# A change to a kernel

A Trainium2 kernel in Tile. Each change is traced through the code before it is run; then its result is given, and at the end why.

## The inputs

From the reference program:

~~~python
D_MODEL = 1024
BATCH = 1
SEQ = 512
DEPTH = 1
D_MIX = D_MODEL
HEAD_SIZE = 64
RWKV_DIM = D_MIX // 2
RWKV_HEADS = RWKV_DIM // HEAD_SIZE
POOL_DIM = D_MIX - RWKV_DIM
POOL_WINDOWS = (2, 4, 8, 16)
POOL_GROUPS = len(POOL_WINDOWS)
POOL_GROUP_DIM = POOL_DIM // POOL_GROUPS
DECAY_LORA = max(32, int(round(1.8 * D_MODEL ** 0.5 / 32)) * 32)
AAA_LORA = max(32, int(round(1.8 * D_MODEL ** 0.5 / 32)) * 32)
GATE_LORA = max(32, int(round(0.6 * D_MODEL ** 0.8 / 32)) * 32)
N_DIR = 2
RWKV_IN = 3 * RWKV_DIM + N_DIR * DECAY_LORA + N_DIR * AAA_LORA + GATE_LORA
D_IN = RWKV_IN + POOL_DIM
RWKV_SPLITS = (RWKV_DIM, 2 * RWKV_DIM, 3 * RWKV_DIM,
               3 * RWKV_DIM + N_DIR * DECAY_LORA,
               3 * RWKV_DIM + N_DIR * DECAY_LORA + N_DIR * AAA_LORA)
GN_EPS = 64e-5
RMS_EPS = 1e-5
N_KEYS = 128
N_EXPERTS = N_KEYS * N_KEYS
PEER_HEADS = 8
PEER_TOPK = 16
PEER_QDIM = 256
PEER_KHALF = PEER_QDIM // 2
PEER_BLOCK = 128
DEPTH_2 = 2
CHUNK = 64
def setup_inputs(seed=0):
    out = dict(first_inputs(seed))
    for name, value in second_inputs(seed + 1).items():
        if name != "x":
            out[name + "_2"] = value
    return out
def setup_inputs(seed=0):
    import zlib
    import numpy as np
    out = dict(_drawn_inputs(seed))
    spreads = {}
    factors = {'mem_norm_2': 8.0,
     'gla_gate_b_2': 3.506,
     'gla_out_norm_2': 13.565,
     'mem_qk_norm_2': 8.0,
     'conv_b_2': 2.848}
    for name, (base, spread) in spreads.items():
        noise = np.random.default_rng([zlib.crc32(name.encode()), seed]).standard_normal(out[name].shape)
        drawn = base * np.exp(spread * noise) if base else spread * noise
        out[name] = __import__('jax').numpy.asarray(drawn.astype(out[name].dtype))
    for name, factor in factors.items():
        out[name] = (out[name] * factor).astype(out[name].dtype)
    return out
~~~

## The kernel

This version passes the check below. Parts that the changes do not touch are left out, as marked.

~~~python
from contextlib import ExitStack
import math
import numpy as np
import concourse.bass as bass
import concourse.tile as tile
from concourse import mybir
F32 = mybir.dt.float32
F32R = mybir.dt.float32r
BF16 = mybir.dt.bfloat16
U32 = mybir.dt.uint32
AF = mybir.ActivationFunctionType
ALU = mybir.AluOpType
# ... lines 13 to 15 left out
S = 512
NT = 4
# ... lines 18 to 29 left out
        self.parts, self.at, self.n = [], {}, 0
# ... lines 31 to 36 left out
        self.at[name] = self.n
# ... lines 38 to 40 left out
def layout1(i):
# ... lines 42 to 75 left out
    lv = np.zeros((64, 2, 64), f)
# ... lines 77 to 81 left out
    c["mlv"] = np.tile(lv.reshape(64, 128), (2, 1))
# ... lines 83 to 91 left out
    at, n, parts = {}, 0, []
    for k, v in c.items():
        at[k] = (n, v.shape[1])
# ... lines 95 to 100 left out
def mm3(nc, out, l, r, start, stop):
    nc.tensor.matmul(out=out, lhsT=l[0], rhs=r[0], start=start, stop=False)
    nc.tensor.matmul(out=out, lhsT=l[0], rhs=r[1], start=False, stop=False)
    nc.tensor.matmul(out=out, lhsT=l[1], rhs=r[0], start=False, stop=stop)
def split(nc, hi, lo, src, eng=None):
    nc.scalar.activation(out=hi, in_=src, func=AF.Copy)
    (eng or nc.vector).tensor_tensor(out=lo, in0=src, in1=hi.bitcast(F32), op=ALU.subtract)
def rsqrt(nc, pool, m):
    V = nc.vector
# ... lines 110 to 112 left out
    V.reciprocal(out=r, in_=r)
    V.tensor_tensor(out=t, in0=m, in1=r, op=ALU.mult)
    V.scalar_tensor_tensor(out=t, in0=t, scalar=-0.5, in1=r, op0=ALU.mult, op1=ALU.mult)
    V.scalar_tensor_tensor(out=t, in0=t, scalar=1.5, in1=r, op0=ALU.add, op1=ALU.mult)
# ... lines 117 to 133 left out
def norm_hT(g, w_row, eps, hT, ps, tag, src=None, side="left", tiles=range(4)):
    nc, tc = g.nc, g.tc
    rt = dict(side=side, reuse_waits="tile")
    with tc.tile_pool(name="nrmw", bufs=1, **rt) as pw, tc.tile_pool(name="nrm", bufs=2, **rt) as p, \
            tc.tile_pool(name="nrms", bufs=4, **rt) as small:
        xs = {}
        wbc = pw.tile([128, D], F32, name="wbc")
        for n, tb in enumerate(tiles if src is not None else ()):
# ... lines 142 to 145 left out
        if src is None:
            nc.sync.dma_start(out=wbc, in_=w_row.partition_broadcast(128))
        for tb in tiles:
            xt = g.x[:, tb] if src is None else xs[tb]
            xn = p.tile([128, D], F32, tag="xn", name="xn", bufs=2 if src is None else 4)
            norm_rows(g, xt, wbc, eps, xn, small)
            transpose_split(g, xn, hT, tb, ps, tag)
def load_split(g, pool, src, shape, tag, eng=None, rawtag="raw", dma=None):
    nc = g.nc
    raw = pool.tile(shape, F32, tag=rawtag, name="raw")
    (dma or nc.sync).dma_start(out=raw, in_=src)
    hi = pool.tile(shape, F32R, tag=tag + "h", name=tag + "h")
    lo = pool.tile(shape, F32R, tag=tag + "l", name=tag + "l")
    split(nc, hi, lo, raw, eng)
# ... lines 160 to 167 left out
def scratch(g, dp):
# ... lines 169 to 172 left out
    g.yg = dp.tile([4, 4, 128, S], F32, name="yg")
    g.scr = dp.tile([2, 3, 2, 2, 8, 4160], F32, name="scr")
def mixer(g, I):
    nc, tc = g.nc, g.tc
    V, A, G = nc.vector, nc.scalar, nc.gpsimd
    es = ExitStack()
    with es:
        w = Ctx()
        kp = es.enter_context(tc.tile_pool(name="m_keep", bufs=1))
        w.p = es.enter_context(tc.tile_pool(name="w_p", bufs=2))
# ... lines 183 to 192 stand in the diff
        w.WC = [kp.tile([128, 2, 8], F32, name=f"WC{j}") for j in range(4)]
        w.ps = es.enter_context(tc.tile_pool(name="w_ps", bufs=2, space=PSUM))
        w.it = "i"
        mid = es.enter_context(ExitStack())
        with ExitStack() as tmp, tc.tile_pool(name="m_h", bufs=1, side="right") as hp, tc.tile_pool(name="m_w", bufs=WINB, side="right") as wp, \
                tc.tile_pool(name="m_ps", bufs=2, space=PSUM) as pm, tc.tile_pool(name="w_pt", bufs=1, space=PSUM) as w.pt, \
                tc.tile_pool(name="w_pi", bufs=2, space=PSUM) as w.pi, tc.tile_pool(name="w_pr", bufs=1, space=PSUM) as w.pr:
# ... lines 200 to 203 left out
            pvt = kp.tile([128, nv], F32, name="pvt")
            nc.sync.dma_start(out=pvt, in_=I["pv1"])
            at, ca = g.at["pv1"], g.at["cst1"]
            def col(name, j=0, rows=slice(0, 128)):
# ... lines 208 to 214 left out
            c0 = kp.tile([128, 16], F32, name="c0")
            V.tensor_tensor(out=c0, in0=pvt[:, at["mu0"]:at["mu0"] + 16], in1=pvt[:, at["mu1"]:at["mu1"] + 16], op=ALU.add)
            V.tensor_scalar(out=c0, in0=c0, scalar1=-1.0, scalar2=1.0, op0=ALU.mult, op1=ALU.add)
            w.oka = kp.tile([128, 4], F32, name="oka")
            V.tensor_scalar(out=w.oka, in0=pvt[:, at["k_a"]:at["k_a"] + 4], scalar1=-1.0, scalar2=1.0, op0=ALU.mult, op1=ALU.add)
            w.half = kp.tile([128, 17], F32, name="half")
            for q, n in enumerate(("w00", "w01", "a00", "a01")):
                V.tensor_scalar(out=w.half[:, 4 * q:4 * q + 4], in0=pvt[:, at[n]:at[n] + 4], scalar1=0.5, scalar2=None, op0=ALU.mult)
            G.memset(w.half[:, 16:17], 0.5)
            w.oz = kp.tile([128, S], BF16, name="oz")
            G.memset(w.oz, 1.0)
            G.memset(w.oz[:, ::64], 0.0)
            w.i = mid.enter_context(tc.tile_pool(name="w_i", bufs=1, reuse_waits="tile"))
            w.rk = tmp.enter_context(tc.tile_pool(name="w_rk", bufs=1, reuse_waits="tile"))
            w.e = tmp.enter_context(tc.tile_pool(name="w_e", bufs=1, reuse_waits="tile"))
            w.wdT = w.rk.tile([128, S], F32, name="wdT")
            w.adT = w.rk.tile([128, S], F32, name="adT")
            w.msc = const(kp, "msc", [128, 128])
# ... lines 233 to 236 left out
            with tc.tile_pool(name="m_t", bufs=1, side="right") as tp:
                gd = []
                for b in ORDER:
# ... lines 240 to 250 left out
                    for half in range(2):
                        hi = wp.tile([128, 4 * m], F32R, tag="wih", name="wih")
                        lo = wp.tile([128, 4 * m], F32R, tag="wil", name="wil")
                        raw = wp.tile([128, 4 * m], F32, tag="wir", name="wir", bufs=RAWB)
# ... lines 255 to 307 left out
                    else:
# ... lines 309 to 323 left out
                        a, _ = ca["rc"]
# ... lines 325 to 333 left out
                        nc.sync.dma_start(out=g.yg[0, i], in_=yf)
                    if b == TERMS_AT[0]:
                        Ps = [wkv_terms(g, w, 0)]
                        run(wkv_scores(g, w, Ps[0]))
                        run(wkv_inverse(g, w, Ps[0]))
                    if b == TERMS_AT[1]:
                        Ps.append(wkv_terms(g, w, 1))
                        run(wkv_scores(g, w, Ps[1]))
                        run(wkv_inverse(g, w, Ps[1]))
# ... lines 343 to 345 left out
                    if b == 15:
                        for i in range(4):
# ... lines 348 to 350 left out
                            p = pm.tile([128, S], F32, tag="mm", name="pmm")
                            nc.tensor.matmul(out=p, lhsT=gu[0], rhs=gd[0], start=True, stop=False)
                            nc.tensor.matmul(out=p, lhsT=gu[1], rhs=gd[1], start=False, stop=True)
                            yf = tp.tile([128, S], F32, tag="sh", name="yf", bufs=2)
                            A.activation(out=yf, in_=p, func=AF.Copy)
                            nc.sync.dma_start(out=g.yg[1, i], in_=yf)
        rt = dict(side="right", reuse_waits="tile")
# ... lines 358 to 367 stand in the diff
        w.y = res.enter_context(tc.tile_pool(name="w_y", bufs=1, **rt))
        w.g = res.enter_context(tc.tile_pool(name="w_g", bufs=1, **rt))
# ... lines 370 to 434 stand in the diff
        g.hT = tuple(xp.tile([128, KD, S], F32R, name=f"hT{q}") for q in "hl")
        for tb in range(NT):
            nc.sync.dma_start(out=g.x[:, tb], in_=I["x"][tb * 128:(tb + 1) * 128, :])
            for half in range(2):
                xs = g.x[:, tb, half * 512:(half + 1) * 512]
                V.tensor_tensor(out=xs, in0=acc[half, tb], in1=xs, op=ALU.add)
def run(steps):
    for _ in steps:
        pass
# ... lines 444 to 447 left out
    nc.scalar.activation(out=r, in_=m, func=AF.Abs_reciprocal_sqrt)
    nc.vector.tensor_tensor(out=t, in0=m, in1=r, op=ALU.mult)
    nc.vector.scalar_tensor_tensor(out=t, in0=t, scalar=-0.5, in1=r, op0=ALU.mult, op1=ALU.mult)
    nc.vector.scalar_tensor_tensor(out=r, in0=t, scalar=1.5, in1=r, op0=ALU.add, op1=ALU.mult)
ORDER = list(range(20))
TERMS_AT = (6, 9, 12, 15)
# ... lines 454 to 460 stand in the diff
    nc = g.nc
    V, A = nc.vector, nc.scalar
    m = w.e.tile([128, 2, S], F32, tag="u", name="m")
    t = w.e.tile([128, 2, S], F32, tag="W", name="t")
    for jj in range(2):
        j = 2 * h + jj
        V.tensor_scalar(out=kk[:, jj], in0=kt[:, jj], scalar1=w.col("k_k", j), scalar2=None, op0=ALU.mult)
        sq = t[:, jj]
        A.activation(out=sq, in_=kk[:, jj], func=AF.Square)
        p = w.ps.tile([128, S], F32, tag="p", name="p")
        nc.tensor.matmul(out=p, lhsT=w.bo, rhs=sq, start=True, stop=True)
        V.tensor_scalar(out=m[:, jj], in0=p, scalar1=1e-24, scalar2=None, op0=ALU.max)
    r = w.e.tile([128, 2, S], F32, tag="y0", name="r")
    rsqrt_wide(g, m, r, t)
    V.tensor_tensor(out=kk, in0=kk, in1=r, op=ALU.mult)
    for jj in range(2):
        nc.sync.dma_start(out=g.rkk[2 * h + jj, :, 2], in_=kk[:, jj])
def wkv_set(g, w, j, pool, apool):
    P = Ctx()
    P.j, P.WC = j, w.WC[j]
    P.sc = pool.tile([128, 2, 8, 2, 128], F32, tag="sc", name="sc")
    P.BN = pool.tile([128, 2, 8, 128], F32, tag="BN", name="BN")
    P.TT = pool.tile([128, 2, 8, 64], F32, tag="TT", name="TT")
    P.AR = [apool.tile([128, 8, 128], F32, tag=f"AR{d}", name="AR") for d in range(2)]
    return P
def wkv_load(g, w, j, pool, apool):
    P = wkv_set(g, w, j, pool, apool)
    for d in range(2):
        g.nc.sync.dma_start(out=P.AR[d].rearrange("p c t -> p (c t)"), in_=g.spill[j - 2, d, 0])
        for e in range(2):
            q = slice(64 * e, 64 * e + 64)
            g.nc.sync.dma_start(out=w.BK[d][q, :, e], in_=g.spill[j - 2, d, 1, q].rearrange("p (c a t) -> p c a t", c=8, a=2))
    return P
def wkv_terms(g, w, j, spill=None):
    nc = g.nc
    V, A, G = nc.vector, nc.scalar, nc.gpsimd
    tp, ps, col = w.e, w.pt, w.col
    P = None if spill is not None else wkv_set(g, w, j, w.p, w.a)
# ... lines 499 to 513 left out
        V.tensor_scalar(out=sg[:, d], in0=sg[:, d], scalar1=0.5, scalar2=0.5, op0=ALU.mult, op1=ALU.add)
    y0 = tp.tile([128, 2, S], F32, tag="y0", name="y0")
    u = tp.tile([128, 2, S], F32, tag="u", name="u")
    A.activation(out=y0, in_=sg, func=AF.Exp, scale=-CE)
    A.activation(out=u, in_=sg, func=AF.Tanh, scale=0.5 * CE)
    W = tp.tile([128, 2, S], F32, tag="W", name="W")
# ... lines 520 to 523 left out
        V.scalar_tensor_tensor(out=v, in0=y, scalar=1.0, in1=v, op0=ALU.add, op1=ALU.mult)
        V.scalar_tensor_tensor(out=v, in0=v, scalar=-1.0, in1=y, op0=ALU.add, op1=ALU.add)
        V.scalar_tensor_tensor(out=v, in0=y, scalar=1.0, in1=v, op0=ALU.add, op1=ALU.mult)
        V.scalar_tensor_tensor(out=y, in0=v, scalar=-0.5, in1=y, op0=ALU.mult, op1=ALU.add)
        V.tensor_tensor_scan(out=v, data0=w.oz, data1=sg[:, d], initial=0.0, op0=ALU.mult, op1=ALU.add)
        G.tensor_copy(out=w1[:, d, ::64], in_=y0[:, d, ::64])
        G.memset(y0[:, d, ::64], 0.0)
        V.tensor_tensor_scan(out=W[:, d], data0=y, data1=w1[:, d], initial=0.0, op0=ALU.mult, op1=ALU.add)
    A.activation(out=u, in_=u, func=AF.Exp, scale=CE)
    A.activation(out=a, in_=a, func=AF.Identity, scale=0.5, bias=w.half[:, 16:17])
    kd, bT = sg, a
    for d in range(2):
        A.activation(out=kd[:, d], in_=a[:, d], func=AF.Identity, scale=col("k_a", j), bias=w.oka[:, j:j + 1])
        G.tensor_tensor(out=kd[:, d], in0=k[d], in1=kd[:, d], op=ALU.mult)
        G.tensor_tensor(out=bT[:, d], in0=kk[d], in1=a[:, d], op=ALU.mult)
    for d in range(2):
        V.tensor_tensor(out=y0[:, d], in0=W[:, d], in1=u[:, d], op=ALU.mult)
        V.scalar_tensor_tensor(out=y0[:, d], in0=y0[:, d], scalar=2.0, in1=u[:, d], op0=ALU.subtract, op1=ALU.mult, reverse0=True)
    G.tensor_copy(out=w.WC[j], in_=W[:, :, 63::64])
    for d in range(2):
        AR = P.AR[d] if P else tp.tile([128, 8, 128], F32, tag="ARs", name="AR")
        BK = w.BK[d]
        k3, W3, y3, kd3, b3 = chunks(kk[d]), chunks(W[:, d]), chunks(y0[:, d]), chunks(kd[:, d]), chunks(bT[:, d])
        V.scalar_tensor_tensor(out=AR[:, :, 1:64], in0=k3[:, :, 1:], scalar=-1.0, in1=W3[:, :, 0:63], op0=ALU.mult, op1=ALU.mult)
        V.tensor_scalar(out=AR[:, :, 0], in0=k3[:, :, 0], scalar1=-1.0, scalar2=None, op0=ALU.mult)
# ... lines 549 to 552 left out
        (G if d else V).tensor_tensor(out=AR[:, :, 64:128], in0=chunks(r[d]), in1=W3, op=ALU.mult)
# ... lines 554 to 559 left out
    G.tensor_tensor(out=s, in0=kd[:, 0], in1=kd[:, 1, ::-1], op=ALU.add)
    V.scalar_tensor_tensor(out=s, in0=r[0], scalar=col("r_k", j), in1=s, op0=ALU.mult, op1=ALU.mult)
    p = ps.tile([128, S], F32, tag="t", name="p")
    nc.tensor.matmul(out=p, lhsT=w.bo, rhs=s, start=True, stop=True)
    A.activation(out=s, in_=p, func=AF.Copy)
# ... lines 565 to 568 left out
    V, A = nc.vector, nc.scalar
# ... lines 570 to 585 left out
def wkv_inverse(g, w, P):
    nc = g.nc
    V, A, G = nc.vector, nc.scalar, nc.gpsimd
    ps, ip = w.pi, w.i
    E = [slice(0, 64), slice(64, 128)]
# ... lines 591 to 604 left out
    T0 = ip.tile([128, 2, 8, 64], F32, tag="T0", name="T0")
    pr = T0[:, 0].rearrange("p a b -> p (a b)")
    q2 = T0[:, 1, 0]
# ... lines 608 to 610 left out
    V.tensor_copy(out=bT[:, :, 1, 0], in_=bX[:, :, 0, 1])
    for t in (2, 3):
        w3 = pr[:, 0:4 * t * t].rearrange("p (b c k) -> p b c k", b=4, c=t)
        V.tensor_tensor(out=w3, in0=bX[:, :, 0:t, t][:, :, None, :].to_broadcast([128, 4, t, t]),
                        in1=bT[:, :, 0:t, 0:t].rearrange("p b k c -> p b c k"), op=ALU.mult)
        V.tensor_reduce(out=bT[:, :, t, 0:t], in_=w3, axis=AX.X, op=ALU.add)
    for h in (4, 8):
        nb, n3, lo, hi = 8 // h, [128, h, h, h], slice(0, h), slice(h, 2 * h)
# ... lines 619 to 621 left out
        for b in range(nb):
            V.tensor_tensor(out=w4[:, b], in0=bX[:, b, lo, hi].rearrange("p k s -> p s k")[:, :, None, :].to_broadcast(n3),
                            in1=bT[:, b, lo, lo].rearrange("p k c -> p c k")[:, None].to_broadcast(n3), op=ALU.mult)
        V.tensor_reduce(out=q2[:, 0:nb * h * h], in_=pr[:, 0:nb * h * h * h].rearrange("p (x k) -> p x k", k=h), axis=AX.X, op=ALU.add)
        for b in range(nb):
            V.tensor_tensor(out=w4[:, b], in0=bT[:, b, hi, hi][:, :, None, :].to_broadcast(n3),
                            in1=p3[:, b].rearrange("p k c -> p c k")[:, None].to_broadcast(n3), op=ALU.mult)
        for b in range(nb):
            V.tensor_reduce(out=bT[:, b, hi, lo], in_=w4[:, b], axis=AX.X, op=ALU.add)
    Tt = X
    G.tensor_copy(out=Tt, in_=Tb.rearrange("p s t -> p t s"))
    TT = P.TT
    for src, dr, dst in ((Tb, ts, T0), (Tt, tts, TT)):
        nc.sync.dma_start(out=diag(dr), in_=src)
        for d in range(2):
# ... lines 637 to 667 stand in the diff
    pc, j = w.pc, P.j
    E = [slice(0, 64), slice(64, 128)]
    P.oT = w.g.tile([128, S], F32, tag="oT", name="oT", bufs=2)
    po = Z = None
    def carry(out, e, nxt, i):
        for d in range(2):
            V.scalar_tensor_tensor(out=out[:, d], in0=nxt[e][0][E[e], 2, d], scalar=P.WC[E[e], d, i:i + 1],
                                   in1=nxt[e][2][E[e], d], op0=ALU.mult, op1=ALU.add)
    late = None
    def second():
        i, z, po = late
        for e, q in enumerate(E):
            for d in range(2):
                nc.tensor.matmul(out=po[q, d, i % 4], lhsT=z[:, e, d], rhs=P.sc[:, d, i, e, 64:128],
                                 start=False, stop=(i % 4 == 3 and d == 1))
        if i == 3:
            A.activation(out=P.oT[:, 0:256], in_=po[:, 0], func=AF.Copy)
            A.activation(out=P.oT[:, :255:-1].rearrange("p (c t) -> p c t", c=4), in_=po[:, 1], func=AF.Copy)
        elif i == 7:
            f = P.oT[:, 256:512].rearrange("p (c t) -> p c t", c=4)
            b = P.oT[:, 255::-1].rearrange("p (c t) -> p c t", c=4)
            V.tensor_tensor(out=f, in0=po[:, 0], in1=f, op=ALU.add)
            V.tensor_tensor(out=b, in0=po[:, 1], in1=b, op=ALU.add)
    for i in range(8):
        if i % ZC == 0:
            Z = w.z.tile([128, ZC, 2, 2, 64], F32, tag=f"Z{j % 2}", name="Z")
            for e in range(2):
                for d in range(2):
                    nc.sync.dma_start(out=Z[E[1 - e], :, e, d], in_=g.vnat[d, i * 64:(i + ZC) * 64, (2 * j + e) * 64:(2 * j + e + 1) * 64]
                                      .rearrange("(c t) f -> t c f", c=ZC))
                if i == 0:
                    G.memset(Z[E[e], 0, e], 0.0)
                else:
                    carry(Z[E[e], 0, e], e, nxt, i - 1)
# ... lines 702 to 704 left out
        for e, q in enumerate(E):
            pm = pc.tile([128, 3, 2, 64], F32, tag=f"y{e}{j % 2}", name="pm")
            for d in range(2):
                nc.tensor.matmul(out=pm[q, 0, d], lhsT=P.sc[:, d, i, e, 0:64], rhs=z[:, e, d], start=True, stop=True)
# ... lines 709 to 711 left out
        yield 0
        if late:
            second()
        yield 1
        if i % 4 == 0:
            po = pc.tile([128, 2, 4, 64], F32, tag=f"o{j % 2}", name="o")
        for e, q in enumerate(E):
            for d in range(2):
                nc.tensor.matmul(out=po[q, d, i % 4], lhsT=z[q, e, d], rhs=P.AR[d][q, i, 64:128], start=(i % 4 == 0 and d == 0), stop=False)
            if i < 7:
                sw = w.y.tile([128, 2, 64], F32, tag=f"sw{e}{j % 2}", name="sw")
                G.tensor_tensor(out=sw[q], in0=z[q, e], in1=P.WC[q, :, i:i + 1].to_broadcast([64, 2, 64]), op=ALU.mult)
                nxt[e].append(sw)
        yield 2
        for e, q in enumerate(E):
            pm, y = nxt[e][:2]
            for d in range(2):
                nc.tensor.matmul(out=pm[q, 1, d], lhsT=P.TT[q, d, i], rhs=y[q, d], start=True, stop=True)
# ... lines 730 to 733 left out
        yield 3
        if i < 7:
            for e, q in enumerate(E):
                pm = nxt[e][0]
                for d in range(2):
                    nc.tensor.matmul(out=pm[q, 2, d], lhsT=P.BN[:, d, i, q], rhs=z[:, e, d], start=True, stop=True)
                if n is not None:
                    carry(n[q, e], e, nxt, i)
        late = (i, z, po)
# ... lines 743 to 768 stand in the diff
    t = vt
    rsqrt_wide(g, m, r, t)
    V.tensor_tensor(out=r, in0=o, in1=r, op=ALU.mult)
# ... lines 772 to 780 stand in the diff
TOPK_OFF = (0, 16, 24, 29, 33, 36, 38, 40, 42, 43, 44, 45, 46, 47, 48, 49)
NCAND = 50
WCH = 32
LAST = 4
SIDE_AT = 91
ON_U = (124, 125)
LATE_G = 40
FILL = (4.0, 0.2, 0.3, 0.7, 24.0)
EARLY = 38
# ... lines 790 to 804 left out
    at, n, parts = {}, 0, []
    for k, v in c.items():
        at[k] = (n, v.shape[1])
# ... lines 808 to 811 left out
def topk16(V, vals, idx, src, tmp):
    V.max(out=vals[:, 0:8], in_=src)
    V.max_index(out=idx[:, 0:8], in_max=vals[:, 0:8], in_values=src)
    V.match_replace(out=tmp, in_to_replace=vals[:, 0:8], in_values=src, imm_value=-3.0e38)
    V.max(out=vals[:, 8:16], in_=tmp)
    V.max_index(out=idx[:, 8:16], in_max=vals[:, 8:16], in_values=tmp)
def peer(g, I):
    nc, tc = g.nc, g.tc
    V, A, G = nc.vector, nc.scalar, nc.gpsimd
    es = ExitStack()
    with es:
        hp = es.enter_context(tc.tile_pool(name="p_h", bufs=1))
# ... lines 824 to 830 left out
        kp = wes.enter_context(tc.tile_pool(name="p_k", bufs=1))
# ... lines 832 to 835 left out
        G.iota(iota, pattern=[[1, 128]], base=0, channel_multiplier=0, allow_small_or_imprecise_dtypes=True)
        with tc.tile_pool(name="p_q", bufs=1) as qp:
            vals = qp.tile([128, NT, 16, 16], F32, name="vals")
            idx = qp.tile([128, NT, 16, 16], U32, name="idx")
            with tc.tile_pool(name="p_n", bufs=2) as np_, tc.tile_pool(name="p_n1", bufs=1) as n1, \
                    tc.tile_pool(name="p_ns", bufs=4) as small, \
                    tc.tile_pool(name="p_w", bufs=3) as wp, tc.tile_pool(name="p_ps", bufs=2, space=PSUM) as ps:
# ... lines 843 to 850 left out
                for b in range(16):
# ... lines 852 to 858 left out
                    p = ps.tile([128, NT, 128], F32, tag="sc", name="psc")
# ... lines 860 to 863 left out
                    for tb in range(NT):
                        tmp = np_.tile([128, 128], F32, tag="tmp", name="tmp")
# ... lines 866 to 868 left out
            def first(j):
                hi, lo = load_split(g, up, I["u_l"][j], [128, 1024], "u", G if j < EARLY else V)
                p = sp_.tile([128, 512], F32, tag="S", name="S")[:, 0:TD]
                for k in range(KD):
                    mm3(nc, p, (hi[:, k * 128:(k + 1) * 128], lo[:, k * 128:(k + 1) * 128]), (hT[0][:, k, 0:TD], hT[1][:, k, 0:TD]),
                        k == 0, k == KD - 1)
                    if k < KD - 1:
                        yield
                gls[j] = gp.tile([128, TD], F32, tag="gl", name="gl")
                A.activation(out=gls[j], in_=p, func=AF.Gelu)
                yield
            early = (None for j in range(EARLY) for _ in first(j))
            due = [0.0]
# ... lines 882 to 889 left out
            with tc.tile_pool(name="p_t", bufs=2) as tp, tc.tile_pool(name="p_t1", bufs=1) as t1, \
                    tc.tile_pool(name="p_tp", bufs=2, space=PSUM) as ps, tc.tile_pool(name="p_ta", bufs=1, space=PSUM) as pa:
# ... lines 892 to 900 left out
                for tb in range(NT):
# ... lines 902 to 911 left out
                    sc = tp.tile([128, 8, 16], F32, tag="sc", name="sc")
                    pos = tp.tile([128, 8, 16], U32, tag="pos", name="pos")
                    for h in range(8):
                        tmp = tp.tile([128, NCAND], F32, tag="tmp", name="tmp")
                        topk16(V, sc[:, h], pos[:, h], cand[:, h], tmp)
                    ga = gate3.rearrange("p (h k) -> p h k", h=8) if tb == 3 else tp.tile([128, 8, 16], F32, tag="ga", name="ga")
# ... lines 918 to 949 left out
                for s_, (src, dst) in enumerate(((i1T, i1s), (i2T, i2s))):
                    acc = pa.tile([128, S], F32, tag=f"acc{s_}", name=f"acc{s_}")
# ... lines 952 to 968 left out
        with tc.tile_pool(name="p_r", bufs=3) as rp, tc.tile_pool(name="p_st", bufs=2) as stp, \
                tc.tile_pool(name="p_rp", bufs=3, space=PSUM) as ps:
# ... lines 971 to 988 left out
        JG = 4
        pk = dict(reuse_waits="tile")
        op = es.enter_context(tc.tile_pool(name="p_o", bufs=1, space=PSUM))
        vp = es.enter_context(tc.tile_pool(name="p_v", bufs=2, **pk))
        wg = es.enter_context(tc.tile_pool(name="p_wg", bufs=2, **pk))
# ... lines 994 to 996 left out
        acc = [[op.tile([128, 512], F32, name=f"o{tb}{h}") for h in range(2)] for tb in reversed(range(NTD))][::-1]
# ... lines 998 to 1021 left out
        W, held = None, []
        sm = es.enter_context(tc.tile_pool(name="p_sm", bufs=2))
        side = layers_side(g, I, tuple(t[:, :, 0:256] for t in hT), up, gp, sp_, sm)
        with tc.manual_schedule(engines={mybir.EngineType.Pool}):
            for j in range(128):
# ... lines 1027 to 1030 left out
                vraw = vq[0].tile([128, 1024], F32, tag="raw", name="raw")
# ... lines 1032 to 1041 left out
                if j % JG == 0:
                    W = wg.tile([128, TD // WCH, JG, WCH], F32, tag="W", name="W")
# ... lines 1044 to 1067 left out
        with tc.tile_pool(name="p_fs", bufs=4) as small:
# ... lines 1069 to 1087 left out
    o, at = {}, {}
# ... lines 1089 to 1130 left out
def setup4(g, I):
    nc = g.nc
    V, A = nc.vector, nc.scalar
    lam_init = 0.8 - 0.6 * math.exp(-0.3 * 0)
    g.nlam = g.cpool.tile([128, 1], F32, name="nlam")
    with g.tc.tile_pool(name="lam", bufs=1) as tp:
        lv = tp.tile([128, 4, 64], F32, name="lv")
        nc.sync.dma_start(out=lv, in_=I["lamv"].partition_broadcast(128).rearrange("p o (a b) -> p (o a) b", a=4))
        lp = tp.tile([128, 2, 64], F32, name="lp")
        V.tensor_tensor(out=lp, in0=lv[:, 0:4:2], in1=lv[:, 1:4:2], op=ALU.mult)
        le = tp.tile([128, 2], F32, name="le")
        V.tensor_reduce(out=le, in_=lp, axis=AX.X, op=ALU.add)
        A.activation(out=le, in_=le, func=AF.Exp)
        V.tensor_tensor(out=g.nlam, in0=le[:, 1:2], in1=le[:, 0:1], op=ALU.subtract)
        V.tensor_scalar(out=g.nlam, in0=g.nlam, scalar1=-lam_init, scalar2=None, op0=ALU.add)
    g.don = g.cpool.tile([128, 1], F32, name="don")
    V.tensor_scalar(out=g.don, in0=g.c3("don"), scalar1=1.0 - lam_init, scalar2=None, op0=ALU.mult)
    g.dq = g.cpool.tile([128, 1], F32, name="dq")
    V.tensor_scalar(out=g.dq, in0=g.c3("dqk0"), scalar1=0.125, scalar2=None, op0=ALU.mult)
    g.mqg = [g.cpool.tile([128, 1], F32, name=f"mqg{l}") for l in range(2)]
    for l in range(2):
        V.tensor_scalar(out=g.mqg[l], in0=g.c3(f"mqk{l}0"), scalar1=0.125, scalar2=None, op0=ALU.mult)
# ... lines 1153 to 1157 left out
def load_w(g, wp, src, n, pool):
    nc = g.nc
    raw = wp.tile([128, n], F32, tag="raw", name="raw", bufs=3)
    nc.sync.dma_start(out=raw, in_=src)
    hi = wp.tile([128, n], F32R, tag="wh", name="wh")
    lo = wp.tile([128, n], F32R, tag="wl", name="wl")
    split(nc, hi, lo, raw, nc.gpsimd if pool else None)
    return hi, lo
def project(g, wT, hT, width, wp, ps, evac, tiles=range(4)):
    nc = g.nc
    ws = [load_w(g, wp, wT[:, k * width:(k + 1) * width], width, k % 2) for k in range(KD)]
    for tb in tiles:
# ... lines 1170 to 1174 left out
def layers_side(g, I, mT, up, gp, sp, small):
    nc = g.nc
    V, A, G = nc.vector, nc.scalar, nc.gpsimd
    psum = lambda shape: sp.tile(shape, F32, tag="S", name="pside")
# ... lines 1179 to 1181 left out
    bs = up.tile([128, 1024], F32, tag="raw", name="bs")[0:6, 0:640]
# ... lines 1183 to 1185 left out
        A.activation(out=bs[:, a:a + n], in_=p[0:6, 0:n], func=AF.Copy)
    nc.sync.dma_start(out=g.bscr, in_=bs[:, None, :].to_broadcast([6, 128, 640]))
    yield
    for l in range(2):
# ... lines 1190 to 1192 left out
            xt = up.tile([128, 1024], F32, tag="raw", name="xin")
# ... lines 1194 to 1202 left out
        acc = [psum([128, 512]) for mt in range(2)]
# ... lines 1204 to 1233 left out
    V, A, G = nc.vector, nc.scalar, nc.gpsimd
    sq = tp.tile([128, 256], F32, tag="msq", name="msq")
    A.activation(out=sq, in_=v, func=AF.Square)
    rs = small.tile([128, 4], F32, tag="rs4", name="rs4")
    head_rstd(g, small, rs, heads(sq), 4, 64, EPS2)
    V.tensor_tensor(out=heads(sq), in0=heads(v), in1=rs[:, :, None].to_broadcast([128, 4, 64]), op=ALU.mult)
# ... lines 1240 to 1243 left out
def cross(g, l, qT, kz, vm, yT, tp, small, pool):
    nc = g.nc
    V, A, G = nc.vector, nc.scalar, nc.gpsimd
    for j in range(2):
# ... lines 1248 to 1270 left out
        po = pool["oT"].tile([128, S], F32, tag="oT", name="pom")
# ... lines 1272 to 1299 left out
def layer(g, I, l):
# ... lines 1301 to 1303 left out
    with ExitStack() as es:
        pool_ = lambda n, b, **k: es.enter_context(tc.tile_pool(name=n, bufs=b, reuse_waits="tile", **k))
# ... lines 1306 to 1319 left out
        last = (3, 4, 5) if l else (4, 5)
        yT = {k: tuple(hT[q][:, k] for q in range(2)) if k in last else
              tuple(yp.tile([128, S], F32R, name=f"y{k}{q}") for q in range(2)) for k in range(8)}
        (gla if l else diff)(g, I, l, es, hT, yT, kz, vm, mqT, gs, wp, tp, small, pool)
    conv_ffn(g, I, l)
def diff(g, I, l, es, hT, yT, kz, vm, mqT, gs, wp, tp, small, pool):
    nc, tc = g.nc, g.tc
    V, A, G = nc.vector, nc.scalar, nc.gpsimd
    if True:
        ap = es.enter_context(tc.tile_pool(name="d_a", bufs=1, reuse_waits="tile"))
# ... lines 1330 to 1350 left out
        def attend(h):
            oT = pool["oT"].tile([128, S], F32, tag="oT", name="oT")
            for tb in range(NT):
# ... lines 1354 to 1377 left out
                po = pool["po"].tile([128, 128], F32, tag="po", name="po")
# ... lines 1379 to 1396 left out
        ap = es.enter_context(tc.tile_pool(name="d_t", bufs=1, reuse_waits="tile"))
# ... lines 1398 to 1409 left out
def gla(g, I, l, es, hT, yT, kz, vm, mqT, gs_, wp, tp, small, pool):
    nc, tc = g.nc, g.tc
    V, A, G = nc.vector, nc.scalar, nc.gpsimd
    if True:
        ap = es.enter_context(tc.tile_pool(name="g_a", bufs=1, reuse_waits="tile"))
# ... lines 1415 to 1465 left out
        def attend(h):
# ... lines 1467 to 1482 left out
            sc = scs[h % 2]
# ... lines 1484 to 1501 left out
            for tb in range(NT):
                v = vN[:, tb, h]
                po = pool["po"].tile([128, 192], F32, tag="po", name="po")
# ... lines 1505 to 1535 left out
        ap = es.enter_context(tc.tile_pool(name="g_b", bufs=1, reuse_waits="tile"))
# ... lines 1537 to 1559 left out
def conv_ffn(g, I, l):
    nc, tc = g.nc, g.tc
    V, A, G = nc.vector, nc.scalar, nc.gpsimd
    rt = dict(reuse_waits="tile")
    with ExitStack() as es:
# ... lines 1565 to 1593 left out
        with tc.tile_pool(name="f_pd", bufs=1, space=PSUM, **rt) as ps:
            acc = [[ps.tile([128, 512], F32, name=f"dn{half}{tb}") for tb in range(NT)] for half in (1, 0)][::-1]
# ... lines 1596 to 1653 left out
~~~

## The check

Each version is built for the chip and then run in the instruction-level simulator with its race detector on. The run must end, and the outputs must be finite and agree with the reference within bounds. A version can fail by a data race, a semaphore race, a deadlock, NaN or inf, wrong values, a read of memory that it has not written, or a refusal by the build. The simulator fills memory that was never written with NaN and refuses most reads of bytes that still belong to an earlier tile. Tile gives a tile its slot at its first write; tiles of one tag take their slots in the order in which the code first writes them, while other ready work may be reordered; a deadlock over slots is found when the kernel is built.

## Change 1, to the kernel above

~~~diff
--- before.py
+++ after.py
@@ -183,10 +183,11 @@
         w.a = es.enter_context(tc.tile_pool(name="w_a", bufs=2))
         w.I = I
         w.BK = [kp.tile([128, 8, 2, 2, 64], F32, name=f"BK{d}") for d in range(2)]
-        w.C = [kp.tile([128, 8, 128], F32, name="C")] * 2
-        w.M = [kp.tile([128, 8, 128], F32, name="M")] * 2
+        w.C = [[kp.tile([128, 8, 128], F32, name="C")] * 2] * 2
+        w.M = [[kp.tile([128, 8, 128], F32, name="M")] * 2] * 2
+        w.late = False
         for d in range(2):
-            for t in (w.BK[d].rearrange("p c e a t -> p c (e a t)"), w.C[d], w.M[d]):
+            for t in (w.BK[d].rearrange("p c e a t -> p c (e a t)"), (w.C, w.M)[d][0][0]):
                 n = t.shape[2] // 2
                 for e in range(2):
                     G.memset(t[64 * e:64 * e + 64, :, n * (1 - e):n * (2 - e)], 0.0)
@@ -358,10 +359,9 @@
         tmp = es.enter_context(ExitStack())
         mid.close()
         p2 = tmp.enter_context(tc.tile_pool(name="w_p2", bufs=2, reuse_waits="tile"))
-        w.i = tmp.enter_context(tc.tile_pool(name="w_i2", bufs=2, reuse_waits="tile"))
-        w.M = [w.M[0], tmp.enter_context(tc.tile_pool(name="w_m2", bufs=1)).tile([128, 8, 128], F32, name="M2")]
-        for e in range(2):
-            G.memset(w.M[1][64 * e:64 * e + 64, :, 64 * (1 - e):64 * (2 - e)], 0.0)
+        invs = tmp.enter_context(ExitStack())
+        w.i = invs.enter_context(tc.tile_pool(name="w_i2", bufs=2, reuse_waits="tile"))
+        M2 = invs.enter_context(tc.tile_pool(name="w_m2", bufs=1)).tile([128, 8, 128], F32, name="M2")
         res = es.enter_context(ExitStack())
         w.z = res.enter_context(tc.tile_pool(name="w_z", bufs=2, **rt))
         aR = res.enter_context(tc.tile_pool(name="w_ar", bufs=2, **rt))
@@ -370,65 +370,94 @@
         w.pi, w.it = w.ps, "p"
         w.pc = es.enter_context(tc.tile_pool(name="w_pc", bufs=1, space=PSUM, reuse_waits="tile"))
         def weave(a, b, fill, plan):
-            ga, gb, due = wkv_chain(g, w, Ps[a]), wkv_chain(g, w, Ps[b]), 0.0
+            ga, gb, due, n = wkv_chain(g, w, Ps[a]), wkv_chain(g, w, Ps[b]), 0.0, -1
             for k in ga:
                 next(gb)
-                due += plan[k]
-                while due >= 1:
+                n += k == 0
+                due += SHARE[k] * plan[min(n, 7)]
+                while due >= 0.999:
                     due -= 1
                     next(fill, None)
             run(fill)
         def later():
-            inv = []
             for j in (2, 3):
                 Ps.append(wkv_load(g, w, j, p2, aR))
                 yield from wkv_scores(g, w, Ps[j])
+                if j == 3:
+                    for d in range(2):
+                        z = w.BK[d].rearrange("p c e a t -> p (c e a t)").rearrange("p (n u x) -> p n u x", n=2, u=8)
+                        w.C[d] = [z[:, n] for n in range(2)]
+                        for n in range(2):
+                            for e in range(2):
+                                G.memset(z[64 * e:64 * e + 64, n, :, 64 * (1 - e):64 * (2 - e)], 0.0)
+                    for e in range(2):
+                        G.memset(M2[64 * e:64 * e + 64, :, 64 * (1 - e):64 * (2 - e)], 0.0)
+                    w.M, w.late = [[C0, M0], [M2, M2]], True
                 inv.append(wkv_inverse(g, w, Ps[j]))
-                next(inv[-1])
+                if j == 2:
+                    next(inv[-1])
+            next(inv[-1])
             for _ in zip(*inv):
                 yield
-        def outs(*js):
-            for j in js:
-                yield from wkv_out(g, w, Ps[j])
+            for i in inv:
+                run(i)
+        inv, C0, M0 = [], w.C[0][0], w.M[0][0]
+        w.C = [None, None]
+        w.po = [(w.ps, "p")] * 2 + [(w.pc, "o0"), (w.pc, "o1")]
+        acc, ys = {}, {}
         with tc.manual_schedule(engines={mybir.EngineType.PE}):
             weave(0, 1, later(), PLAN[0])
-            weave(2, 3, outs(0, 1), PLAN[1])
-            run(outs(2, 3))
-        y = Ps[3].y
+            invs.close()
+            op = tmp.enter_context(tc.tile_pool(name="m_o", bufs=2, reuse_waits="tile"))
+            Y = [w.p.tile([128, 8, S], F32R, tag="sc", name="Y") for _ in range(2)]
+            for k in range(8):
+                ys[k] = tuple(t[:, k] for t in Y)
+            for k in range(4, 8):
+                t = op.tile([128, S], F32, tag="raw", name="yl", bufs=3)
+                nc.sync.dma_start(out=t, in_=g.yg[0, k % 4])
+                split(nc, *ys[k], t)
+            where = [(w.ps, "p")] * 2 + [(w.pc, f"{n}{q}") for q in range(2) for n in ("y0", "y1")] + [(w.pc, "o0"), (w.pc, "o1")]
+            def new_acc(n):
+                pool, tag = where[n]
+                acc[n // 4, n % 4] = pool.tile([128, S], F32, tag=tag, name="acc")
+            def outs(*js):
+                for j in js:
+                    yield from wkv_out(g, w, Ps[j], ys[j])
+            def out_terms(half, tbs, ks):
+                for k in ks:
+                    wo = load_w(g, op, I["w_out_l"][k * 128:(k + 1) * 128, half * 512:(half + 1) * 512], 512, k % 2)
+                    for tb in tbs:
+                        t = slice(tb * 128, (tb + 1) * 128)
+                        mm3(nc, acc[half, tb], (ys[k][0][:, t], ys[k][1][:, t]), wo, k == KS[0], k == KS[-1])
+                        yield
+            def beside():
+                yield from outs(0, 1)
+                for n in range(2):
+                    new_acc(n)
+                yield from out_terms(0, (0, 1), KS[:6])
+            weave(2, 3, beside(), PLAN[1])
+            for n in range(2, 6):
+                new_acc(n)
+            a, b = outs(2), outs(3)
+            next(a)
+            next(b)
+            run(out_terms(0, (2, 3), KS[:6]))
+            run(a)
+            run(b)
+            run(out_terms(1, (0, 1), KS[:6]))
+            for n in range(6, 8):
+                new_acc(n)
+            run(out_terms(1, (2, 3), KS[:6]))
+            wo = {}
+            for k in KS[6:]:
+                for half in range(2):
+                    wo[k, half] = load_w(g, op, I["w_out_l"][k * 128:(k + 1) * 128, half * 512:(half + 1) * 512], 512, half)
+            for tb in range(NT):
+                t = slice(tb * 128, (tb + 1) * 128)
+                for half in range(2):
+                    for k in KS[6:]:
+                        mm3(nc, acc[half, tb], (ys[k][0][:, t], ys[k][1][:, t]), wo[k, half], k == KS[0], k == KS[-1])
         tmp.close()
-        op = es.enter_context(tc.tile_pool(name="m_o", bufs=3, reuse_waits="tile"))
-        acc, ys = {}, {}
-        def out_terms(half, ks, first, last, tbs=range(NT)):
-            for k in ks:
-                wo = load_w(g, op, I["w_out_l"][k * 128:(k + 1) * 128, half * 512:(half + 1) * 512], 512, k % 2)
-                for tb in tbs:
-                    t = slice(tb * 128, (tb + 1) * 128)
-                    mm3(nc, acc[half, tb], (ys[k][0][:, t], ys[k][1][:, t]), wo, first and k == ks[0], last and k == ks[-1])
-        where = [(w.ps, "p")] * 2 + [(w.pc, f"{n}{q}") for q in range(2) for n in ("y0", "y1", "o")]
-        def new_acc(half, tb):
-            pool, tag = where[4 * half + tb]
-            acc[half, tb] = pool.tile([128, S], F32, tag=tag, name="acc")
-        early = (4, 5, 6, 7, 0, 1, 2)
-        for k in early:
-            t = op.tile([128, S], F32, tag="raw", name="yl")
-            nc.sync.dma_start(out=t, in_=g.yg[0 if k >= 4 else 2, k % 4])
-            ys[k] = tuple(op.tile([128, S], F32R, name=f"y{k}{q}", bufs=1) for q in range(2))
-            split(nc, *ys[k], t)
-        for tb in range(NT):
-            new_acc(0, tb)
-        out_terms(0, early, True, False)
-        for tb in range(3):
-            new_acc(1, tb)
-        out_terms(1, early, True, False, range(3))
-        ys[3] = tuple(op.tile([128, S], F32R, name=f"y3{q}", bufs=1) for q in range(2))
-        split(nc, *ys[3], y)
-        new_acc(1, 3)
-        out_terms(1, early, True, False, (3,))
-        wo = [load_w(g, op, I["w_out_l"][384:512, half * 512:(half + 1) * 512], 512, half) for half in range(2)]
-        for tb in range(NT):
-            for half in range(2):
-                t = slice(tb * 128, (tb + 1) * 128)
-                mm3(nc, acc[half, tb], (ys[3][0][:, t], ys[3][1][:, t]), wo[half], False, True)
         res.close()
         xp = g.es.enter_context(tc.tile_pool(name="xp", bufs=1, **rt))
         g.x = xp.tile([128, NT, D], F32, name="x")
@@ -454,7 +483,9 @@
 ON_POOL = range(10)
 ZERO_AT = 6
 ZC = 2
-PLAN = ((0, 0, 0, 1, 2, 0), (0, 0, 0, 0, 1, 0))
+SHARE = (0, 0, 0, 0.4, 0.6, 0)
+PLAN = ((6, 6, 6, 6, 0, 0, 0, 4), (2,) * 8)
+KS = (4, 5, 6, 7, 0, 1, 2, 3)
 BY_HALVES = (0, 1)
 RAWB, WINB = 2, 3
 def wkv_keys(g, w, h, kt, kk):
@@ -637,31 +668,50 @@
             for e, q in enumerate(E):
                 nc.sync.dma_start(out=dst[q, d], in_=full(dr, d, e))
     yield
-    for lv in range(2):
-        for d in range(2):
-            C, M, t0, tt = w.C[d], w.M[P.j % 2], T0[:, d], TT[:, d]
-            p = ps.tile([128, 8, 64], F32, tag=w.it, name="p")
-            for e, q in enumerate(E):
-                (V if e else G).tensor_tensor(out=C[q, :, q], in0=P.sc[q, d, :, e, 0:64], in1=w.mlv[q, lv:lv + 1, :].to_broadcast([64, 8, 64]), op=ALU.mult)
-                if lv == 1:
-                    A.activation(out=P.sc[q, d, :, e, 0:64], in_=P.AR[d][q, :, 0:64], func=AF.Copy)
-            for u in range(8):
-                nc.tensor.matmul(out=p[:, u], lhsT=C[:, u], rhs=t0[:, u], start=True, stop=True)
-            for q in E:
-                A.activation(out=M[q, :, q], in_=p[q], func=AF.Copy)
-            yield
-            if lv == 0:
-                p = ps.tile([128, 8, 64], F32, tag=w.it, name="p")
-                for u in range(8):
-                    for q in E:
-                        nc.tensor.matmul(out=p[q, u], lhsT=tt[q, u], rhs=M[q, u, q], start=True, stop=True)
-                V.tensor_tensor(out=t0, in0=p, in1=t0, op=ALU.add)
-                yield
+    Cs = {}
+    def mask(lv, d):
+        C = Cs[lv, d] = w.C[P.j % 2][d]
+        for e, q in enumerate(E):
+            (V if e else G).tensor_tensor(out=C[q, :, q], in0=P.sc[q, d, :, e, 0:64], in1=w.mlv[q, lv:lv + 1, :].to_broadcast([64, 8, 64]), op=ALU.mult)
+            if lv == 1:
+                A.activation(out=P.sc[q, d, :, e, 0:64], in_=P.AR[d][q, :, 0:64], func=AF.Copy)
+    def first(lv, d):
+        if (lv, d) not in Cs:
+            mask(lv, d)
+        p = ps.tile([128, 8, 64], F32, tag=w.it, name="p")
+        for u in range(8):
+            nc.tensor.matmul(out=p[:, u], lhsT=Cs[lv, d][:, u], rhs=T0[:, d, u], start=True, stop=True)
+        for e, q in enumerate(E):
+            if e and w.late:
+                V.tensor_copy(out=w.M[P.j % 2][d][q, :, q], in_=p[q])
+            else:
+                A.activation(out=w.M[P.j % 2][d][q, :, q], in_=p[q], func=AF.Copy)
+    def rest(lv, d):
+        M, t0, tt = w.M[P.j % 2][d], T0[:, d], TT[:, d]
+        if lv == 0:
             p = ps.tile([128, 8, 64], F32, tag=w.it, name="p")
             for u in range(8):
-                nc.tensor.matmul(out=p[:, u], lhsT=M[:, u], rhs=tt[:, u], start=True, stop=True)
-            V.tensor_tensor(out=tt, in0=p, in1=tt, op=ALU.add)
+                for q in E:
+                    nc.tensor.matmul(out=p[q, u], lhsT=tt[q, u], rhs=M[q, u, q], start=True, stop=True)
+            V.tensor_tensor(out=t0, in0=p, in1=t0, op=ALU.add)
             yield
+        p = ps.tile([128, 8, 64], F32, tag=w.it, name="p")
+        for u in range(8):
+            nc.tensor.matmul(out=p[:, u], lhsT=M[:, u], rhs=tt[:, u], start=True, stop=True)
+        V.tensor_tensor(out=tt, in0=p, in1=tt, op=ALU.add)
+        yield
+    for lv in range(2):
+        if w.M[P.j % 2][0] is w.M[P.j % 2][1]:
+            for d in range(2):
+                first(lv, d)
+                yield
+                yield from rest(lv, d)
+        else:
+            for d in range(2):
+                first(lv, d)
+                yield
+            for d in range(2):
+                yield from rest(lv, d)
 def wkv_chain(g, w, P):
     nc = g.nc
     V, A, G = nc.vector, nc.scalar, nc.gpsimd
@@ -743,26 +793,26 @@
         yield 4
     second()
     yield 5
-def wkv_out(g, w, P):
+def wkv_out(g, w, P, ys):
     nc = g.nc
     V, A, G = nc.vector, nc.scalar, nc.gpsimd
-    ps, tp, j, o = w.ps, w.g, P.j, P.oT
+    (pool, tag), tp, j, o = w.po[P.j], w.g, P.j, P.oT
     def half(t, c):
         return t[:, c:c + 4].rearrange("p a b -> p (a b)")
-    vt = half(w.C[0], 0)
+    vt = half(w.C[0][j % 2], 0)
     nc.sync.dma_start(out=vt, in_=g.vts[j])
-    bn = half(w.C[0], 4)
+    bn = half(w.C[0][j % 2], 4)
     nc.sync.dma_start(out=bn, in_=g.yg[3, j])
-    gt = half(w.M[0], 0)
+    gt = half(w.C[1][j % 2], 0)
     nc.sync.dma_start(out=gt, in_=g.yg[1, j])
     G.tensor_tensor(out=bn, in0=bn, in1=vt, op=ALU.mult)
-    p = ps.tile([128, S], F32, tag="p", name="p")
+    p = pool.tile([128, S], F32, tag=tag, name="p")
     nc.tensor.matmul(out=p, lhsT=w.bo, rhs=o, start=True, stop=True)
     V.scalar_tensor_tensor(out=o, in0=p, scalar=-1.0 / 64, in1=o, op0=ALU.mult, op1=ALU.add)
     yield
-    m = half(w.M[0], 4)
+    m = half(w.C[1][j % 2], 4)
     A.activation(out=m, in_=o, func=AF.Square)
-    p = ps.tile([128, S], F32, tag="p", name="p")
+    p = pool.tile([128, S], F32, tag=tag, name="p")
     nc.tensor.matmul(out=p, lhsT=w.bo, rhs=m, start=True, stop=True)
     V.tensor_scalar(out=m, in0=p, scalar1=1.0 / 64, scalar2=64e-5, op0=ALU.mult, op1=ALU.add)
     r = tp.tile([128, S], F32, tag="r", name="r")
@@ -772,9 +822,7 @@
     A.activation(out=r, in_=r, func=AF.Identity, scale=w.col("lnw", j), bias=w.col("lnb", j))
     V.tensor_tensor(out=r, in0=r, in1=bn, op=ALU.add)
     V.tensor_tensor(out=r, in0=r, in1=gt, op=ALU.mult)
-    P.y = r
-    if j < 3:
-        nc.sync.dma_start(out=g.yg[2, j], in_=r)
+    split(nc, *ys, r)
     yield
 NTD = 3
 TD = NTD * 128
~~~

### Trace

1. The hunks in order.
 - Setup: `w.C` and `w.M` become nested lists over one tile each. `w.late` is new, and the memset loop takes `(w.C, w.M)[d][0][0]`.
 - Pools: `w_i2` and `w_m2` move to a stack `invs`, and `M2` is no longer zeroed at once.
 - Weave: `SHARE` times `PLAN` gives the pace. `later()` turns `w.BK` into C buffers and the old C into an M buffer. `w.po` names PSUM tags for the output steps. `invs.close()` is followed by pool `m_o` with `bufs=2`. `Y` takes tag `sc` of `w_p`. The output projection moves inside `manual_schedule` for PE.
 - Constants: `SHARE`, `PLAN`, `KS`.
 - `wkv_inverse`: split into `mask`, `first`, `rest`.
 - `wkv_out`: takes `ys`, a PSUM tag by `j`, scratch in `w.C`, and ends in `split`.

2. Zeros at setup. For d=0 and 1 the loop covers BK0 with C, and BK1 with M. For C and M `n = 128 // 2 = 64`, so rows 64e to 64e+63 have columns 64(1-e) to 64(2-e) zeroed. Both off-diagonal blocks of both tiles are written, and both BK tiles too.

3. The BK views. BK is 8·2·2·64 = 2048 elements, and `(n u x)` with n=2, u=8 gives x=128, so `z[:, n]` is [128,8,128], the shape of C. The memsets come after `yield from wkv_scores` for j=3, the last printed user of BK, and zero exactly the blocks that `mask` never writes. `mask` writes `C[q, :, q]` before the matmul reads it. Do any inverses see `w.C = [None, None]`? Inverse 2 runs only to its first `yield` at j=2, and `w.C[P.j % 2][d]` is read after it. By then j=3 has filled both entries. Whether lines 565 to 604 use `w.C` is not printed.

4. M buffers. For j=0,1 `w.M[j%2][0] is w.M[j%2][1]` holds, giving the old sequential order. For j=2 the pair is `[C0, M0]`, distinct tiles, both with zero off-diagonals from setup. For j=3 it is `[M2, M2]`, zeroed in `later`. In the distinct branch at lv=0, `first(0,0)`, `first(0,1)`, then `rest(0,0)` updates t0 from the old tt and afterwards updates tt, as before. At lv=1 `first` reads t0 already updated for both d. The arithmetic is unchanged.

5. Yield counts. Distinct: lv0 2 + 4, lv1 2 + 2, total 10. Shared: lv0 3·2, lv1 2·2, total 10. `zip` keeps the two in step, and `run(i)` finishes what is left. Nothing is dropped.

6. `V.tensor_copy(out=..., in_=p[q])` reads fp32 PSUM into SBUF, legal for VectorE. It shares a bank with the ScalarE read of the other half. Those are different quadrants, which the Trainium skill's PSUM page says do not collide, and the bank tracking orders them anyway.

7. `wkv_out` pace. It has two yields. `PLAN[1]` gives about 2 advances per chunk, so outs 0 and 1 are traced by about chunk 2. `oT` has 2 slots in `w_g`. Chain 2 first writes its `oT` in `second()` for i=3, during chunk 4, so the old `oT` has had its last read in code order. That slot wait is met.

8. PSUM. `w_ps` has two banks under `p`. Tags y00, y10, y01, y11, o0, o1 hold six more, 8 in all. `where` lists p, p, y00, y10, y01, y11, o0, o1. acc 0 and 1 are taken after outs(0, 1), and outs 2 and 3 use o0 and o1. acc 2 to 5 take the y tags after the chains, and acc 6 and 7 take o0 and o1 after `run(a)` and `run(b)`. Each slot's earlier readers precede it in code.

9. `Y`: 8·512 = 4096 words, as `sc` with 2·8·2·128 = 4096. Its two slots are those of `Ps[0].sc` and `Ps[1].sc`, last read by weave(0, 1). `ys[4..7]` are written by `split` before their use, `ys[0]` and `ys[1]` by outs(0,1), `ys[2]` and `ys[3]` by `a` and `b`. KS[:6] = (4,5,6,7,0,1) needs only ready ones.

10. Pool stack: `w_z`, `w_y` and `w_g` are on the right, and the `w_ar` line too carries `**rt`. `invs` is the top on the left when closed. `m_o` holds 3·2 KiB raw plus 4·2 KiB of wh and wl, 14 KiB, in the room given up by `w_i2` and `w_m2`.

11. Slots of `m_o` inside `out_terms`. `load_w` makes `hi = wp.tile([128, n], F32R, tag="wh", name="wh")` with no bufs of its own, so 2 slots, likewise `wl`. Each load's matmuls follow it directly: k=4 takes slot 0, k=5 slot 1, k=6 slot 0 after k=4's matmuls. That closes.

12. The last block. KS[6:] = (2, 3). The loop makes four loads before any of their matmuls: wo[2,0], wo[2,1], wo[3,0], wo[3,1]. Can four live in two slots?
 - wo[2,0] takes one `wh` slot, wo[2,1] the other, once the preceding `out_terms` matmuls are done.
 - The first write of wo[3,0] is `nc.scalar.activation(out=hi, ...)`, which needs the slot of wo[2,0].
 - wo[2,0] is read at tb=0, 1, 2 and 3, half 0, k=2. Its release depends on the tb=3 matmul.
 - PE order is the written one, since the block is indented under `tc.manual_schedule(engines={mybir.EngineType.PE})`: tb=0, half=0, k=2 (three matmuls), then tb=0, half=0, k=3, which reads wo[3,0].
 - That k=3 matmul waits for the write of wo[3,0], the write waits for the tb=3 read of wo[2,0], and that read stands behind the k=3 matmul on PE.

13. Can something else break this cycle? Free reordering could run all k=2 matmuls first, but PE is held to code order here. The raw tag has 3 slots and is freed by the splits, so it is no help. The removed code held only two such loads (`for half in range(2)`, one k) in a pool with `bufs=3`; the new one holds four with `bufs=2`. The cycle is closed whatever the timing.

14. Weighing. Steps 2 to 11 show no race, unwritten read or wrong value in printed code. The cycle of step 12 is certain on every schedule and is met when slots are assigned, so before any simulation. The forecast is that the build reports a deadlock over the `wh` slots of `m_o`.

Verdict before the run: it deadlocks (chance of passing: 4 in 100).

### Result

The version deadlocked.

~~~text
DeadlockException: Deadlock detected!
Tile wh_4460 (needed by I-4462, InstActivation from kernel.py::106) is waiting for a slot of tag 'wh' (without tag= or offset=, a tile's tag is its name) of pool 'm_o' (bufs=2); all of that tag's slots are held by wh_4448, wh_4454.
If the tiles on a line above must be live at the same time, raise bufs= for their tag or give some of them another tag.
  line 1698, in kernel: with tile.TileContext(nc, schedule_with_timeline_sim=True) as tc:
~~~

## Trying a fix

Step 12 found this fault: `wh_4448`, `wh_4454` and the waiting `wh_4460` fit `wo[2, 0]`, `wo[2, 1]` and `wo[3, 0]`, with `bufs=2` in `m_o`. Finishing k=2 through `out_terms` leaves two final weights, without more SBUF; `wl` is cured likewise.

~~~diff
--- before.py
+++ after.py
@@ -449,6 +449,8 @@
                 new_acc(n)
             run(out_terms(1, (2, 3), KS[:6]))
+            for half in range(2):
+                run(out_terms(half, range(NT), KS[6:7]))
             wo = {}
-            for k in KS[6:]:
+            for k in KS[7:]:
                 for half in range(2):
                     wo[k, half] = load_w(g, op, I["w_out_l"][k * 128:(k + 1) * 128, half * 512:(half + 1) * 512], 512, half)
@@ -456,5 +458,5 @@
                 t = slice(tb * 128, (tb + 1) * 128)
                 for half in range(2):
-                    for k in KS[6:]:
+                    for k in KS[7:]:
                         mm3(nc, acc[half, tb], (ys[k][0][:, t], ys[k][1][:, t]), wo[k, half], k == KS[0], k == KS[-1])
         tmp.close()
~~~

Every k=2 matmul now precedes every k=3 matmul on PE, so both k=2 weight pairs can be released before the two k=3 pairs need their slots. Each accumulator still adds all eight terms, starts at k=4 and stops at k=3. No tile or byte is added to the pools. The remaining risk is a fault that the build's stop hid, such as a race on the reused `w.BK` buffers or in left-out lines. Chance of passing: 85 in 100.

The patched version passed the check.

The run confirms that two k=3 weight pairs fit the two slots and that no hidden fault shows; the patched version was not run on a chip. The patch cures the deadlock. It gives up keeping all four last weights live and alternating k=2 with k=3 per token tile. The subtraction in the split of k=2's half 1 also moves from GpSimd to VectorE.

## Why change 1 failed

The rule comes from the message: a tile waits while all slots of its tag are held, so tiles that must be live together may not outnumber `bufs`. That PE must read them in code order comes from `tc.manual_schedule`. Before the change, two last loads in a pool with `bufs=3` kept these lines safe.

On a chip. The build stops while the instructions are being ordered, so no program exists and nothing reaches a chip.

The trace in hindsight. The forecast was right, by the real cause. Step 12 decided it, and step 13 rightly ruled out reordering.

Step 3 left open whether the left-out lines from 565 to 604 use `w.C`. The patched version keeps that handling and passes in the simulator, so the doubt is settled for the check. The trace named no second fault, and none showed.

To carry over. When a change hoists several loads ahead of a loop whose matmuls alternate between them on a queue held in code order, count the loaded tiles per tag against that tag's `bufs` (the pool's, where the tag sets none), and find which matmul last reads the first tile.
